# A change to a kernel

A Trainium2 kernel in Tile for eight cores. Each change is traced through the code before it is run; then its result is given, and at the end why.

## The inputs

From the reference program:

~~~python
D_MODEL = 1024
BATCH = 1
SEQ = 512
DEPTH = 2
CHUNK = 64
HEAD_DIM = 64
A_HEADS = 8
A_LEFT_CHUNKS = 8
A_BAND = (A_LEFT_CHUNKS + 1) * CHUNK
REL_CLIP = 128
A_WIDTH = A_HEADS * HEAD_DIM
B_HEADS = 8
B_KV_HEADS = 2
B_WINDOW = 128
B_LEFT_CHUNKS = B_WINDOW // CHUNK - 1
B_BAND = (B_LEFT_CHUNKS + 1) * CHUNK
B_WIDTH = B_HEADS * HEAD_DIM
B_KV_WIDTH = B_KV_HEADS * HEAD_DIM
N_BRANCHES = 2
IN_COLS = 3 * A_WIDTH + B_WIDTH + 2 * B_KV_WIDTH + N_BRANCHES * D_MODEL
D_FF = 2816
N_EXPERTS = 8
TOP_K = 2
D_FF_EXPERT = 1408
N_DENSE = (DEPTH + 1) // 2
N_MOE = DEPTH // 2
EPS = 1e-6
NEG_INF = -1e30
kernel_name = "hybrid_chunk_relpos_swa_sink_moe"
_drawn_inputs = setup_float32
def setup_float32(seed: int = 0) -> dict:
    key = jax.random.key(0)
    ks = jax.random.split(key, 20)
    def nrm(k, shape, scale):
        return jax.random.normal(k, shape, jnp.float32) * scale
    return {
        "x": nrm(ks[0], (BATCH, SEQ, D_MODEL), 1.0),
        "norm_mix": 1.0 + nrm(ks[1], (DEPTH, D_MODEL), 0.05),
        "w_in": nrm(ks[2], (DEPTH, D_MODEL, IN_COLS), D_MODEL ** -0.5),
        "b_gate": nrm(ks[3], (DEPTH, N_BRANCHES * D_MODEL), 0.1),
        "rel_bias": nrm(ks[4], (DEPTH, A_HEADS, 2 * REL_CLIP + 1), 0.1),
        "sinks": nrm(ks[5], (DEPTH, B_HEADS), 0.5),
        "w_branch_a": nrm(ks[6], (DEPTH, A_WIDTH, D_MODEL), A_WIDTH ** -0.5),
        "w_branch_b": nrm(ks[7], (DEPTH, B_WIDTH, D_MODEL), B_WIDTH ** -0.5),
        "w_out": nrm(ks[8], (DEPTH, D_MODEL, D_MODEL), D_MODEL ** -0.5),
        "norm_ffn": 1.0 + nrm(ks[9], (DEPTH, D_MODEL), 0.05),
        "ffn_w_gate": nrm(ks[10], (N_DENSE, D_MODEL, D_FF), D_MODEL ** -0.5),
        "ffn_w_up": nrm(ks[11], (N_DENSE, D_MODEL, D_FF), D_MODEL ** -0.5),
        "ffn_w_down": nrm(ks[12], (N_DENSE, D_FF, D_MODEL), D_FF ** -0.5),
        "w_router": nrm(ks[13], (N_MOE, D_MODEL, N_EXPERTS), D_MODEL ** -0.5),
        "moe_w_gate": nrm(ks[14], (N_MOE, N_EXPERTS, D_MODEL, D_FF_EXPERT), D_MODEL ** -0.5),
        "moe_w_up": nrm(ks[15], (N_MOE, N_EXPERTS, D_MODEL, D_FF_EXPERT), D_MODEL ** -0.5),
        "moe_w_down": nrm(ks[16], (N_MOE, N_EXPERTS, D_FF_EXPERT, D_MODEL), D_FF_EXPERT ** -0.5),
        "norm_final": 1.0 + nrm(ks[17], (D_MODEL,), 0.05),
    }
def setup_float32(seed=0):
    import zlib
    import numpy as np
    out = dict(_drawn_inputs(seed))
    spreads = {}
    factors = {'b_gate': 3.989, 'rel_bias': 2.921, 'sinks': 3.804}
    for name, (base, spread) in spreads.items():
        noise = np.random.default_rng([zlib.crc32(name.encode()), seed]).standard_normal(out[name].shape)
        drawn = base * np.exp(spread * noise) if base else spread * noise
        out[name] = __import__('jax').numpy.asarray(drawn.astype(out[name].dtype))
    for name, factor in factors.items():
        out[name] = (out[name] * factor).astype(out[name].dtype)
    return out
def setup_inputs():
    return {k: jnp.asarray(v).astype(jnp.bfloat16) for k, v in setup_float32(0).items()}
~~~

## The kernel

This version passes the check below. Lines that stand in the diff are not repeated here, as marked.

~~~python
from concourse import mybir, bass
from concourse.masks import make_identity
from concourse.kernels.custom_comms.mesh import tile_mesh_allgather_device, tile_mesh_alltoall_device
BF = mybir.dt.bfloat16
F16 = mybir.dt.float16
F32 = mybir.dt.float32
ACT = mybir.ActivationFunctionType
OP = mybir.AluOpType
AX = mybir.AxisListType
G = [list(range(8))]
W8 = ("core_a", "core_b", "hbm")
C = 160
EPS = 1e-6
NEG = -1e30
def input_shard_spec():
    return {
        "x": (None, W8, None),
        "rel_bias": (None, W8, None),
        "sinks": (None, W8),
        "ffn_w_gate": (None, None, W8),
        "ffn_w_up": (None, None, W8),
        "ffn_w_down": (None, W8, None),
        "moe_w_gate": (None, W8, None, None),
        "moe_w_up": (None, W8, None, None),
        "moe_w_down": (None, W8, None, None),
    }
def kernel(tc, ins, outs):
    nc = tc.nc
    pe, dve, act, pool, sp = nc.tensor, nc.vector, nc.scalar, nc.gpsimd, nc.sync
    with tc.sbuf_pool(name="wts", bufs=1) as wp, tc.sbuf_pool(name="cst", bufs=1) as cp, \
            tc.sbuf_pool(name="wrk", bufs=1) as sb, tc.psum_pool(name="ps", bufs=8) as pp, \
# ... lines 32 to 40 stand in the diff
        act.dma_start(out=gstg[32:40], in_=ins["norm_final"].rearrange("(k p) -> k p", p=128))
        sp.dma_start(out=gstg[40:44], in_=ins["b_gate"].rearrange("l (b r) -> (l b) r", b=2)[:, bass.ds(pid * 128, 128)])
        wqk, wv, wgt, wab, wo = [], [], [], [], []
        NOSYNC = mybir.DependencyInfo(mybir.DependencyClass.NoSync, mybir.DependencyReason.DATA)
        SYNC = mybir.DependencyInfo(mybir.DependencyClass.Sync, mybir.DependencyReason.DATA)
        hist = []
# ... lines 47 to 54 stand in the diff
                tc.add_manual_dep(d.ins, anchor[0].ins.name, SYNC, reason="window")
                anchor[0] = None
            hist.append(d)
        def load_qkv(l):
            wqk.append(wp.tile([128, 8, 256], BF, name=f"wqk{l}", tag="wqk"))
            wv.append(wp.tile([128, 8, 128], BF, name=f"wv{l}", tag="wv"))
            win = ins["w_in"][l].rearrange("(k p) c -> p k c", p=128)
            for t, c0, src in (
                (wqk[l], 0, pid * 64), (wqk[l], 64, pid * 64 + 1536),
                (wqk[l], 128, pid * 64 + 512), (wqk[l], 192, (pid // 4) * 64 + 2048),
                (wv[l], 0, pid * 64 + 1024), (wv[l], 64, (pid // 4) * 64 + 2176),
            ):
                ld(t[:, :, c0:c0 + 64], win[:, :, bass.ds(src, 64)])
        def load_g(l):
            wgt.append(wp.tile([128, 8, 256], BF, name=f"wgt{l}", tag="wgt"))
            win = ins["w_in"][l].rearrange("(k p) c -> p k c", p=128)
            for b in range(2):
                for h in range(2):
                    ld(wgt[l][:, 4 * h:4 * h + 4, b * 128:(b + 1) * 128], win[:, 4 * h:4 * h + 4, bass.ds(pid * 128 + (2304 + b * 1024), 128)])
        def load_ab(l):
            wab.append(wp.tile([128, 8, 1024], BF, name=f"wab{l}", tag="wab"))
# ... lines 76 to 103 stand in the diff
            for f in range(0, 11, 2):
# ... lines 105 to 131 stand in the diff
        for l in range(2):
            dve.tensor_copy(extt[:, l, 257:384], rbt[:, l, 256:257].to_broadcast([1, 127]))
            dve.tensor_copy(crow[:, l], rbt[:, l, 256:257].to_broadcast([1, 128]))
        act.dma_start(out=ext[:].rearrange("l c -> (l c)").unsqueeze(0), in_=extt[:].rearrange("o l c -> o (l c)"))
        dT = cp.tile([128, 2, 256], BF, name="dT")
        with nc.allow_non_contiguous_dma(reason="toeplitz"):
            e = ext[:]
            src = bass.AP(tensor=e.tensor, offset=e.offset + 1, ap=[[1, 128], [384, 2], [1, 256]])
            act.dma_start(out=dT[:], in_=src)
        for l in range(2):
            dve.memset(dT[0:64, l, 0:64], NEG)
# ... lines 143 to 149 stand in the diff
        slope = cp.tile([128, 1], F32, name="slope")
        pidv = dve.partition_id()
        dve.tensor_copy(slope[:], sl8[:, bass.ds(pidv, 1)])
        bB = []
        for l in range(2):
            t = cp.tile([128, 193], BF, name=f"bB{l}")
            dve.tensor_scalar(t[:, 0:192], it2[:], slope[:], None, OP.mult)
            dve.memset(t[0:64, 128:192], NEG)
# ... lines 158 to 164 stand in the diff
        pool.iota(iop[:], [[1, 128]], base=0, channel_multiplier=-1, allow_small_or_imprecise_dtypes=True)
        ltri = cp.tile([128, 128], BF, name="ltri")
        dve.tensor_scalar(ltri[:], iop[:], 0.0, None, OP.is_gt)
        iof = cp.tile([128, 128], F32, name="iof")
        pool.iota(iof[:], [[1, 128]], base=-127, channel_multiplier=1, allow_small_or_imprecise_dtypes=True)
        jdb = cp.tile([128, 128], BF, name="jdb")
# ... lines 171 to 238 stand in the diff
                     (1, 3): (3, 0), (1, 0): (3, 193), (1, 2): (4, 0), (1, 1): (4, 193)}
            seen = set()
            def bias_mm(bk, c0, n, lhsT, rhs):
# ... lines 242 to 280 stand in the diff
            act.activation(qT[:], qps[:], ACT.Copy, scale=0.125)
            dve.tensor_copy(kT[:], kps[:])
            act.copy(vT[:], vps_[:])
            for hd, i in order:
                bk, c0, n, nn, k0 = SB[(hd, i)]
                p0 = 64 * hd
                pe.matmul(bk[:, c0:c0 + n], qT[p0:p0 + 64, 128 * i:128 * i + 128], kT[p0:p0 + 64, k0:k0 + n], start=False, stop=True, skip_group_check=True)
            v = sb.tile([128, 4, 128], F16, name="v")
            vps = psum((128, 4, 128), F16)
            for t in range(4):
# ... lines 291 to 311 stand in the diff
                dve.tensor_reduce(nmx[:], bk[:, c0:c0 + nn], AX.X, OP.max, negate=True)
                P = sb.tile([128, 512], F16, name="P", bufs=4)
                sm = sb.tile([128, 1], F32, name="sm", bufs=8)
                e = act.activation(P[:, 0:nn], bk[:, c0:c0 + nn], ACT.Exp, bias=nmx[:], accum_out=sm[:])
# ... lines 316 to 322 stand in the diff
                pt = psum()
                PT = sb.tile([128, 512], F16, name="PT", bufs=3)
                blocks = []
                if hd == 1 and i > 0:
                    pe.matmul(pt[64:128, 0:128], P[:, 0:64], dg[:], start=True, stop=True, skip_group_check=True)
                    pe.matmul(pt[:, 128:256], P[:, 64:192], dg[:], start=True, stop=True, skip_group_check=True)
                    if eng is act:
                        act.copy(PT[64:128, 0:128], pt[64:128, 0:128])
                        act.copy(PT[:, 128:256], pt[:, 128:256])
                    else:
                        dve.tensor_copy(PT[64:128, 0:128], pt[64:128, 0:128])
                        dve.tensor_copy(PT[:, 128:256], pt[:, 128:256])
                    blocks = [(i - 1, 64, 0), (i, 0, 128)]
                else:
                    for j in range(n // 128):
                        pe.matmul(pt[:, j * 128:(j + 1) * 128], P[:, j * 128:(j + 1) * 128], dg[:], start=True, stop=True, skip_group_check=True)
                        blocks.append((j, 0, j * 128))
                    if eng is act:
                        act.copy(PT[:, 0:n], pt[:, 0:n])
                    else:
                        dve.tensor_copy(PT[:, 0:n], pt[:, 0:n])
                return PT, blocks
            def pv(hd, i, PT, blocks):
                p0 = 64 * hd
                for x_, (vt, r0, c) in enumerate(blocks):
# ... lines 348 to 379 stand in the diff
                dve.scalar_tensor_tensor(t1[:], gg[:, 4 * c:4 * c + 4, 1], 1.0, psb[:], OP.add, OP.mult)
# ... lines 381 to 394 stand in the diff
                    for k in range(4):
                        for j in range(4):
                            pe.matmul(po[jh][:, j], wo[l][:, 4 * c + k, (4 * jh + j) * 128:(4 * jh + j + 1) * 128], mT[c][:, k],
                                      start=(c == 0 and k == 0 and j == 0), stop=(c == 1 and k == 3), skip_group_check=True)
            xn = []
            for c in range(2):
# ... lines 401 to 466 stand in the diff
        i8 = sb.tile([64, 8], mybir.dt.uint32, name="i8")
        dve.max_with_indices(m8[:], i8[:], lg[:])
# ... lines 469 to 480 stand in the diff
        dve.tensor_scalar(cb2[:], ite[:], i8f[:, 1:2], w2[:, 1:2], OP.is_equal, OP.mult)
        cb = sb.tile([64, 8], F32, name="cb")
# ... lines 483 to 488 stand in the diff
        msh = sb.tile([128, 4], BF, name="msh")
        dve.memset(msh[:, 0:1], 0.0)
        dve.tensor_copy(msh[:, 1:2], mk[:, 0:1])
        dve.tensor_tensor(msh[:, 2:3], msh[:, 1:2], mk[:, 1:2], OP.add)
        dve.tensor_tensor(msh[:, 3:4], msh[:, 2:3], mk[:, 2:3], OP.add)
        pps = psum((128, 4))
        pe.matmul(pps[:], ltri[:], mk[:], start=True, stop=False)
        pe.matmul(pps[:], ones[:], msh[:], start=False, stop=True)
        posm = sb.tile([128, 4], F32, name="posm")
        dve.scalar_tensor_tensor(posm[:], mk[:], -1000.0, pps[:], OP.mult, OP.add)
        S = sb.tile([128, 4, 256], F16, name="S")
# ... lines 500 to 505 stand in the diff
            for k in range(k0, k0 + kn):
                for a in range(4):
                    m = pe.matmul(ps[:, k - k0], hG[k // 4][:, a, (k % 4) * 128:(k % 4 + 1) * 128], S[:, a, 0:C], start=(a == 0), stop=(a == 3))
                    first = first or m
            if k0 % 4 == 0:
                dve.tensor_copy(hg[:, k0:k0 + kn], ps[:])
            else:
                act.copy(hg[:, k0:k0 + kn], ps[:])
        anchor[0] = first
        md = load_md()
        dgw = sb.tile([128, 4, 128], F16, name="dgw")
        for a in range(4):
            dve.tensor_scalar(dgw[:, a], idh[:], cwv[:, a:a + 1], None, OP.mult)
        STw = sb.tile([128, 2, 512], F16, name="STw")
        for s in range(2):
            ps = psum()
# ... lines 522 to 528 stand in the diff
            for b, w in ((0, mg), (1, mu)):
# ... lines 530 to 537 stand in the diff
            for f in range(11):
                pe.matmul(ps[:], aM[:, f, 0:128], md[:, f, h * 512:(h + 1) * 512], start=(f == 0), stop=(f == 10))
            if h == 0:
                dve.tensor_copy(ys[:, 0:512], ps[:])
            else:
                act.copy(ys[:, 512:1024], ps[:])
        ys2 = sb.tile([128, 512], F16, name="ys2")
        ps4 = [psum() for _ in range(4)]
        for f2 in range(6):
            for h in range(2):
                for fp in range(2):
                    f = 2 * f2 + fp
                    if f < 11:
                        g = 2 * h + fp
                        pe.matmul(ps4[g][32 * g:32 * g + 32], aM[:, f, 128:160], md[:, f, h * 512:(h + 1) * 512], start=(f < 2), stop=(f >= 9), skip_group_check=True)
        for g in range(4):
            if g % 2:
                dve.tensor_copy(ys2[32 * g:32 * g + 32], ps4[g][32 * g:32 * g + 32])
            else:
                act.copy(ys2[32 * g:32 * g + 32], ps4[g][32 * g:32 * g + 32])
        def partm(j, ps):
            h = j // 4
# ... lines 560 to 573 stand in the diff
            sp.dma_start(out=ov[h], in_=og[64 * h:64 * h + 64])
~~~

## The check

Each version is built for the chip and then run in the instruction-level simulator with its race detector on. The run must end, and the outputs must be finite and agree with the reference within bounds. A version can fail by a data race, a semaphore race, a deadlock, NaN or inf, wrong values, a read of memory that it has not written, or a refusal by the build. The simulator fills memory that was never written with NaN and refuses most reads of bytes that still belong to an earlier tile. Tile gives a tile its slot at its first write; tiles of one tag take their slots in the order in which the code first writes them, while other ready work may be reordered; a deadlock over slots is found when the kernel is built.

## Change 1, to the kernel above

~~~diff
--- before.py
+++ after.py
@@ -32,9 +32,11 @@
             tc.tile_pool(name="dr", bufs=1, space=bass.MemoryType.DRAM) as dp:
         def psum(shape=(128, 512), dt=F32):
             return pp.tile(list(shape), dt, name="ps", tag="ps")
+        LNEXP = "natural_log_exp_and_others"
+        pid = sp.partition_id()
         xs = cp.tile([64, 1024], BF, name="xs")
-        sp.dma_start(out=xs[:], in_=ins["x"][0])
-        pid = sp.partition_id()
+        act.dma_start(out=xs[:], in_=ins["x"][0])
+        act.preload_act_table_set(LNEXP)
         gstg = cp.tile([44, 128], BF, name="gstg")
         act.dma_start(out=gstg[0:16], in_=ins["norm_mix"].rearrange("l (k p) -> (l k) p", p=128))
         act.dma_start(out=gstg[16:32], in_=ins["norm_ffn"].rearrange("l (k p) -> (l k) p", p=128))
@@ -47,8 +49,8 @@
         anchor = [None]
         def ld(out, in_):
             d = sp.dma_start(out=out, in_=in_)
-            if len(hist) >= 2:
-                tc.add_manual_dep(d.ins, hist[-2].ins.name, SYNC, reason="pace")
+            if len(hist) >= 3:
+                tc.add_manual_dep(d.ins, hist[-3].ins.name, SYNC, reason="pace")
             if hist:
                 tc.add_manual_dep(d.ins, hist[-1].ins.name, NOSYNC, reason="order")
             if anchor[0] is not None:
@@ -76,28 +78,30 @@
             for h in range(4):
                 for b, n in ((0, "w_branch_a"), (1, "w_branch_b")):
                     ld(wab[l][64 * b:64 * b + 64, 2 * h:2 * h + 2], ins[n][l].rearrange("(r p) d -> p r d", p=64)[:, 2 * h:2 * h + 2])
-        def load_o(l):
-            wo.append(wp.tile([128, 8, 1024], BF, name=f"wo{l}", tag="wo"))
-            for h in range(4):
-                ld(wo[l][:, 2 * h:2 * h + 2], ins["w_out"][l].rearrange("(k p) d -> p k d", p=128)[:, 2 * h:2 * h + 2])
-        def load_ffn():
-            ffw = wp.tile([128, 11 * 1024], BF, name="ffw", tag="ffmd")
-            fg = ffw[:, 0:2816].rearrange("p (k c) -> p k c", k=8)
-            fu = ffw[:, 2816:5632].rearrange("p (k c) -> p k c", k=8)
-            fd = ffw[:, 5632:8704].rearrange("p (k c) -> p k c", k=3)
+        def load_o(l, hs):
+            if len(wo) <= l:
+                wo.append(wp.tile([128, 8, 1024], BF, name=f"wo{l}", tag="wo"))
+            for h in hs:
+                ld(wo[l][:, h:h + 1], ins["w_out"][l].rearrange("(k p) d -> p k d", p=128)[:, h:h + 1])
+        ffw = wp.tile([128, 11 * 1024], BF, name="ffw", tag="ffmd")
+        fg = ffw[:, 0:2816].rearrange("p (k c) -> p k c", k=8)
+        fu = ffw[:, 2816:5632].rearrange("p (k c) -> p k c", k=8)
+        fd = ffw[:, 5632:8704].rearrange("p (k c) -> p k c", k=3)
+        def load_fgu():
             for h in range(2):
                 for t, n in ((fg, "ffn_w_gate"), (fu, "ffn_w_up")):
                     ld(t[:, 4 * h:4 * h + 4], ins[n][0].rearrange("(k p) c -> p k c", p=128)[:, 4 * h:4 * h + 4])
-            ld(fd[:, 0:2], ins["ffn_w_down"][0, 0:256].rearrange("(f p) d -> p f d", p=128))
+        def load_fd():
+            ld(fd[:, 0:1], ins["ffn_w_down"][0, 0:128].rearrange("(f p) d -> p f d", p=128))
+            ld(fd[:, 1:2], ins["ffn_w_down"][0, 128:256].rearrange("(f p) d -> p f d", p=128))
             ld(fd[0:96, 2], ins["ffn_w_down"][0, 256:352])
-            return fg, fu, fd
-        moew = {}
+        mg = wp.tile([128, 8, 1408], BF, name="mg")
+        mu = wp.tile([128, 8, 1408], BF, name="mu")
         def load_gu(ch):
-            for n, t in (("moe_w_gate", "mg"), ("moe_w_up", "mu")):
-                if t not in moew:
-                    moew[t] = wp.tile([128, 8, 1408], BF, name=t)
+            for n, t in (("moe_w_gate", mg), ("moe_w_up", mu)):
                 a, b = ((0, 256), (256, 512), (512, 768), (768, 1024), (1024, 1408))[ch]
-                ld(moew[t][:, :, a:b], ins[n][0, 0].rearrange("(k p) c -> p k c", p=128)[:, :, a:b])
+                for h in range(2):
+                    ld(t[:, 4 * h:4 * h + 4, a:b], ins[n][0, 0].rearrange("(k p) c -> p k c", p=128)[:, 4 * h:4 * h + 4, a:b])
         def load_md():
             md = wp.tile([128, 11, 1024], BF, name="md", tag="ffmd")
             mdv = ins["moe_w_down"][0, 0].rearrange("(k p) c -> p k c", p=128)
@@ -105,27 +109,92 @@
                 ld(md[:, f:f + 2], mdv[:, f:f + 2]) if f < 10 else ld(md[:, 10:11], mdv[:, 10:11])
             return md
         load_qkv(0)
+        idb = cp.tile([128, 128], BF, name="idb")
+        make_identity(nc, idb[:])
+        ones = cp.tile([128, 128], BF, name="ones")
+        dve.memset(ones[:], 1.0)
+        epst = cp.tile([128, 1], F32, name="epst")
+        dve.memset(epst[:], EPS)
+        wz = cp.tile([128, 512], BF, name="wz")
+        dve.memset(wz[:], 0.0)
+        def warm(n, cols=512):
+            if n:
+                ps = psum()
+                for _ in range(n):
+                    pe.matmul(ps[:, 0:cols], ones[:], wz[:, 0:cols], start=True, stop=True, skip_group_check=True)
+        xT = [sb.tile([128, 4, 64], F32, name=f"xT{c}", bufs=2) for c in range(2)]
+        xps = psum((128, 8, 64), BF)
+        for k in range(8):
+            pe.transpose(xps[:, k], xs[:, k * 128:(k + 1) * 128], idb[0:64, 0:64])
+        for c in range(2):
+            dve.tensor_copy(xT[c][:], xps[:, 4 * c:4 * c + 4])
+        gps = psum((128, 44), BF)
+        pe.transpose(gps[:], gstg[:], idb[0:44, 0:44])
+        gn = cp.tile([128, 44], F32, name="gn")
+        dve.tensor_copy(gn[:], gps[:])
+        bh = cp.tile([128, 4], F32, name="bh")
+        dve.tensor_scalar(bh[:], gps[:, 40:44], 0.5, None, OP.mult)
+        def rms(xh, gi, tok=False, w=(0, 0, 0)):
+            warm(w[0])
+            ps = psum((128, 64))
+            xg, sqs = [], []
+            for c in range(2):
+                sq = sb.tile([128, 4, 64], BF, name="sq", bufs=2)
+                act.activation(sq[:], xh[c][:], ACT.Square)
+                sqs.append(sq)
+                for k in range(4):
+                    pe.matmul(ps[:], ones[:], sq[:, k], start=(c == 0 and k == 0), stop=(c == 1 and k == 3))
+                warm(w[1 + c])
+            ln = sb.tile([128, 64], F32, name="ln")
+            act.activation(ln[:], ps[:], ACT.Ln, bias=epst[:], scale=1.0 / 1024)
+            rb = sb.tile([128, 64], F32, name="rb")
+            last = act.activation(rb[:], ln[:], ACT.Exp, scale=-0.5)
+            for c in range(2):
+                t = sb.tile([128, 4, 64], F32, name="xg", bufs=2)
+                dve.tensor_tensor(t[:], xh[c][:], gn[:, gi * 8 + 4 * c:gi * 8 + 4 * c + 4].unsqueeze(2).to_broadcast([128, 4, 64]), OP.mult)
+                xg.append(t)
+            hT = [sb.tile([128, 4, 64], F16, name="hT", bufs=2) for c in range(2)]
+            for c in range(4):
+                dve.tensor_tensor(hT[c // 2][:, 2 * (c % 2):2 * (c % 2) + 2], xg[c // 2][:, 2 * (c % 2):2 * (c % 2) + 2], rb[:].unsqueeze(1).to_broadcast([128, 2, 64]), OP.mult)
+            if not tok:
+                return hT, last
+            p1 = psum((64, 1))
+            for c in range(2):
+                for k in range(4):
+                    pe.matmul(p1[:], sqs[c][:, k], ones[:, 0:1], start=(c == 0 and k == 0), stop=(c == 1 and k == 3))
+            l1 = sb.tile([64, 1], F32, name="l1")
+            act.activation(l1[:], p1[:], ACT.Ln, bias=epst[0:64], scale=1.0 / 1024)
+            r1 = sb.tile([64, 1], F32, name="r1")
+            act.activation(r1[:], l1[:], ACT.Exp, scale=-0.5)
+            return hT, last, xg, r1
+        def xchg(pairs, pat, a2a=False, sizes=None):
+            with tc.collective(replica_groups=G, shared_outs=[p[0] for p in pairs], sems=len(pairs)) as cc:
+                for i, p in enumerate(pairs):
+                    d, s_ = p[0], p[1]
+                    kw = {"rearrange" if a2a else "repeat": pat}
+                    inc = cc.remote_dma_broadcast_einops(d, s_, remote_sem=cc.sems[i], sizes=sizes, **kw)
+                    cc.wait_inc(cc.sems[i], inc, acquire=[d])
+        def gather_h(hT):
+            hA = [sb.tile([128, 8, 2, 64], F16, name=f"hA{c}") for c in range(4)]
+            xchg([(hA[c][:].rearrange("p r k t -> p r (k t)"), hT[c // 2][:, 2 * (c % 2):2 * (c % 2) + 2].rearrange("p k t -> p (k t)")) for c in range(4)], "R p f -> S p R f")
+            return hA
+        def r8(ap):
+            return ap.rearrange("p (r t) -> p r t", r=8)
+        def table(name, after):
+            pl = act.preload_act_table_set(name)
+            tc.add_manual_dep(pl.ins, after.ins.name, NOSYNC, reason="table")
+        hT, e_ = rms(xT, 0)
+        table("exp_and_others", e_)
+        hA0 = gather_h(hT)
         rbt = cp.tile([1, 2, 257], BF, name="rbt")
         act.dma_start(out=rbt[:], in_=ins["rel_bias"].rearrange("l o c -> o l c"))
         ext = dp.tile([2, 384], BF, name="ext")
         snk = cp.tile([128, 2], BF, name="snk")
         act.dma_start(out=snk[:], in_=ins["sinks"].rearrange("l o -> o l").to_broadcast([128, 2]))
-        wr = cp.tile([128, 8, 8], BF, name="wr")
-        act.dma_start(out=wr[:], in_=ins["w_router"][0].rearrange("(k p) e -> p k e", p=128))
-        idb = cp.tile([128, 128], BF, name="idb")
-        make_identity(nc, idb[:])
         idh = cp.tile([128, 128], F16, name="idh")
         dve.tensor_copy(idh[:], idb[:])
-        idf = cp.tile([64, 64], F32, name="idf")
-        dve.tensor_copy(idf[:], idb[0:64, 0:64])
-        onf = cp.tile([64, 128], F32, name="onf")
-        dve.memset(onf[:], 1.0)
-        ones = cp.tile([128, 128], BF, name="ones")
-        dve.memset(ones[:], 1.0)
         onesr = cp.tile([1, 256], BF, name="onesr")
         dve.memset(onesr[:], 1.0)
-        mhalf = cp.tile([64, 1], F32, name="mhalf")
-        dve.memset(mhalf[:], -0.5)
         crow = cp.tile([1, 2, 128], BF, name="crow")
         extt = cp.tile([1, 2, 384], BF, name="extt")
         dve.tensor_copy(extt[:, :, 0:257], rbt[:])
@@ -143,7 +212,8 @@
         it = cp.tile([128, 192], F32, name="it")
         pool.iota(it[:], [[-1, 192]], base=64, channel_multiplier=1, allow_small_or_imprecise_dtypes=True)
         it2 = cp.tile([128, 192], F32, name="it2")
-        act.activation(it2[:], it[:], ACT.Abs)
+        dve.tensor_scalar(it2[:], it[:], -1.0, None, OP.mult)
+        dve.tensor_tensor(it2[:], it2[:], it[:], OP.max)
         sl8 = cp.tile([128, 8], F32, name="sl8")
         for h in range(8):
             dve.memset(sl8[:, h:h + 1], -(2.0 ** -(h + 1)))
@@ -158,7 +228,7 @@
             dve.memset(t[64:128, 0:64], NEG)
             dve.tensor_copy(t[:, 192:193], snk[:, l:l + 1])
             bB.append(t)
-        itc = cp.tile([128, 256], F32, name="itc")
+        itc = cp.tile([128, 256], F16, name="itc")
         pool.iota(itc[:, 0:128], [[1, 128]], base=-1000, channel_multiplier=0, allow_small_or_imprecise_dtypes=True)
         pool.iota(itc[:, 128:256].rearrange("p (g c) -> p g c", g=4), [[0, 4], [1, 32]], base=-872, channel_multiplier=0, allow_small_or_imprecise_dtypes=True)
         iop = cp.tile([128, 128], F32, name="iop")
@@ -171,68 +241,7 @@
         dve.tensor_scalar(jdb[:], iof[:], 0.0, None, OP.is_equal)
         ite = cp.tile([64, 8], F32, name="ite")
         pool.iota(ite[:], [[1, 8]], base=0, channel_multiplier=0, allow_small_or_imprecise_dtypes=True)
-        wr32 = cp.tile([128, 8, 8], F32, name="wr32")
-        dve.tensor_copy(wr32[:], wr[:])
-        gps = psum((128, 44), BF)
-        pe.transpose(gps[:], gstg[:], idb[0:44, 0:44])
-        gn = cp.tile([128, 44], F32, name="gn")
-        dve.tensor_copy(gn[:], gps[:])
-        bh = cp.tile([128, 4], F32, name="bh")
-        dve.tensor_scalar(bh[:], gps[:, 40:44], 0.5, None, OP.mult)
-        xT = [sb.tile([128, 4, 64], F32, name=f"xT{c}", bufs=2) for c in range(2)]
-        xps = psum((128, 8, 64), BF)
-        for k in range(8):
-            pe.transpose(xps[:, k], xs[:, k * 128:(k + 1) * 128], idb[0:64, 0:64])
-        for c in range(2):
-            dve.tensor_copy(xT[c][:], xps[:, 4 * c:4 * c + 4])
-        def rms(xh, gi, f32=False):
-            ps = psum((64, 1))
-            xg = []
-            for c in range(2):
-                sq = sb.tile([128, 4, 64], BF, name="sq", bufs=2)
-                act.activation(sq[:], xh[c][:], ACT.Square)
-                for k in range(4):
-                    pe.matmul(ps[:], sq[:, k], ones[:, 0:1], start=(c == 0 and k == 0), stop=(c == 1 and k == 3))
-            ms = sb.tile([64, 1], F32, name="ms")
-            dve.tensor_scalar(ms[:], ps[:], 1.0 / 1024, EPS, OP.mult, OP.add)
-            for c in range(2):
-                t = sb.tile([128, 4, 64], F32, name="xg", bufs=2)
-                dve.tensor_tensor(t[:], xh[c][:], gn[:, gi * 8 + 4 * c:gi * 8 + 4 * c + 4].unsqueeze(2).to_broadcast([128, 4, 64]), OP.mult)
-                xg.append(t)
-            rstd = sb.tile([64, 1], F32, name="rstd")
-            pool.tensor_tensor(rstd[:], ms[:], mhalf[:], OP.pow)
-            dgr = sb.tile([64, 64], F32, name="dgr")
-            dve.tensor_scalar(dgr[:], idf[:], rstd[:], None, OP.mult)
-            rps = psum((128, 64))
-            pe.matmul(rps[:], onf[:], dgr[:], start=True, stop=True)
-            rb = rps[:].unsqueeze(1).to_broadcast([128, 4, 64])
-            hT, h32 = [], []
-            for c in range(2):
-                h = sb.tile([128, 4, 64], F16, name="hT", bufs=2)
-                dve.tensor_tensor(h[:], xg[c][:], rb, OP.mult)
-                hT.append(h)
-            if not f32:
-                return hT
-            for c in range(2):
-                h = sb.tile([128, 4, 64], F32, name="h32", bufs=2)
-                dve.tensor_tensor(h[:], xg[c][:], rb, OP.mult)
-                h32.append(h)
-            return hT, h32
-        def xchg(pairs, pat, a2a=False, sizes=None):
-            with tc.collective(replica_groups=G, shared_outs=[d for d, _ in pairs], sems=len(pairs)) as cc:
-                for i, (d, s_) in enumerate(pairs):
-                    kw = {"rearrange": pat} if a2a else {"repeat": pat}
-                    inc = cc.remote_dma_broadcast_einops(d, s_, remote_sem=cc.sems[i], sizes=sizes, **kw)
-                    cc.wait_inc(cc.sems[i], inc, acquire=[d])
-        def gather_h(hT):
-            hA = [sb.tile([128, 8, 4, 64], F16, name=f"hA{c}") for c in range(2)]
-            xchg([(hA[c][:].rearrange("p r k t -> p r (k t)"), hT[c][:].rearrange("p k t -> p (k t)")) for c in range(2)], "R p f -> S p R f")
-            return hA
-        def r8(ap):
-            return ap.rearrange("p (r t) -> p r t", r=8)
-        def mixer(l, xT):
-            hT = rms(xT, l)
-            hA = gather_h(hT)
+        def mixer(l, xT, hA):
             SB = {}
             bank = [psum() for _ in range(5)]
             place = {(0, 3): (0, 0), (0, 2): (1, 0), (0, 0): (1, 384), (0, 1): (2, 0),
@@ -242,39 +251,35 @@
                 pe.matmul(bank[bk][:, c0:c0 + n], lhsT, rhs, start=bk not in seen, stop=False, skip_group_check=True)
                 seen.add(bk)
             order = [(0, 3), (1, 3), (0, 2), (1, 2), (0, 1), (1, 1), (0, 0), (1, 0)]
-            for hd, i in order:
-                bk, c0 = place[(hd, i)]
-                if hd == 0:
-                    n = 128 * (i + 1)
-                    if i >= 2:
-                        bias_mm(bk, c0, 128 * (i - 1), crow[:, l], onesr[:, 0:128 * (i - 1)])
-                    if i >= 1:
-                        bias_mm(bk, c0 + 128 * (i - 1), 128, dT[:, l, 128:256], jdb[:])
-                    bias_mm(bk, c0 + 128 * i, 128, dT[:, l, 0:128], jdb[:])
-                    SB[(hd, i)] = (bank[bk], c0, n, n, 0)
-                else:
-                    n = 128 if i == 0 else 192
-                    bias_mm(bk, c0, n + 1, idb[:], bB[l][:, 192 - n:193])
-                    SB[(hd, i)] = (bank[bk], c0, n, n + 1, 0 if i == 0 else 128 * i - 64)
+            def biases():
+                for hd, i in order:
+                    bk, c0 = place[(hd, i)]
+                    if hd == 0:
+                        n = 128 * (i + 1)
+                        if i >= 2:
+                            bias_mm(bk, c0, 128 * (i - 1), crow[:, l], onesr[:, 0:128 * (i - 1)])
+                        if i >= 1:
+                            bias_mm(bk, c0 + 128 * (i - 1), 128, dT[:, l, 128:256], jdb[:])
+                        bias_mm(bk, c0 + 128 * i, 128, dT[:, l, 0:128], jdb[:])
+                        SB[(hd, i)] = (bank[bk], c0, n, n, 0)
+                    else:
+                        n = 128 if i == 0 else 192
+                        bias_mm(bk, c0, n + 1, idb[:], bB[l][:, 192 - n:193])
+                        SB[(hd, i)] = (bank[bk], c0, n, n + 1, 0 if i == 0 else 128 * i - 64)
+            if l == 1:
+                biases()
             qps, kps, vps_ = psum(), psum(), psum()
-            first = None
-            for c in range(2):
+            for c in range(4):
                 for ps, w in ((qps, wqk[l][:, :, 0:128]), (kps, wqk[l][:, :, 128:256]), (vps_, wv[l][:, :, 0:128])):
-                    for k in range(4):
-                        m = pe.matmul(r8(ps[:]), w[:, 4 * c + k], hA[c][:, :, k], start=(c == 0 and k == 0), stop=(c == 1 and k == 3))
-                        if first is None:
-                            first = m
-            anchor[0] = first
+                    for k in range(2):
+                        m = pe.matmul(r8(ps[:]), w[:, 2 * c + k], hA[c][:, :, k], start=(c == 0 and k == 0), stop=(c == 3 and k == 1))
+                if c == 3:
+                    anchor[0] = m
+            load_g(l)
+            load_ab(l)
+            load_o(l, range(0, 4))
             if l == 0:
-                load_g(0)
-                load_ab(0)
-                load_o(0)
-            else:
-                load_g(1)
-                load_ab(1)
-                load_o(1)
-                load_gu(0)
-                load_gu(1)
+                biases()
             qT = sb.tile([128, 512], F16, name="qT")
             kT = sb.tile([128, 512], F16, name="kT")
             vT = sb.tile([128, 512], F16, name="vT")
@@ -291,21 +296,18 @@
                 pe.transpose(vps[:, t], vT[:, t * 128:(t + 1) * 128], idh[:])
             act.copy(v[:], vps[:])
             gT = sb.tile([128, 8, 2, 64], F16, name="gT")
-            gps = []
-            for b in range(2):
-                ps = psum()
-                for c in range(2):
-                    for k in range(4):
-                        pe.matmul(r8(ps[:]), wgt[l][:, 4 * c + k, b * 128:(b + 1) * 128], hA[c][:, :, k], start=(c == 0 and k == 0), stop=(c == 1 and k == 3))
-                gps.append(ps)
             gg = sb.tile([128, 8, 2, 64], F16, name="gg")
-            def gate_out():
-                for b in range(2):
-                    act.activation(gT[:, :, b], r8(gps[b][:]), ACT.Tanh, bias=bh[:, 2 * l + b:2 * l + b + 1], scale=0.5)
-                xchg([(gg[:].rearrange("p r b t -> p r (b t)"), gT[:].rearrange("p r b t -> p r (b t)"))], "R P S F -> S P R F", a2a=True)
+            gps = [None, None]
+            def gate_mm(z):
+                b, c = z // 4, z % 4
+                if c == 0:
+                    gps[b] = psum()
+                for k in range(2):
+                    pe.matmul(r8(gps[b][:]), wgt[l][:, 2 * c + k, b * 128:(b + 1) * 128], hA[c][:, :, k], start=(c == 0 and k == 0), stop=(c == 3 and k == 1))
+            def gate_act(b):
+                return act.activation(gT[:, :, b], r8(gps[b][:]), ACT.Tanh, bias=bh[:, 2 * l + b:2 * l + b + 1], scale=0.5)
             yps = psum()
             y = sb.tile([128, 8, 64], F16, name="y")
-            PTs = {}
             def soft(hd, i):
                 bk, c0, n, nn, k0 = SB[(hd, i)]
                 nmx = sb.tile([128, 1], F32, name="nmx", bufs=8)
@@ -316,7 +318,7 @@
                 rs = sb.tile([128, 1], F32, name="rs", bufs=8)
                 dve.reciprocal(rs[:], sm[:])
                 dg = sb.tile([128, 128], F16, name="dg", bufs=4)
-                dve.tensor_scalar(dg[:], idh[:], rs[:], None, OP.mult)
+                pool.tensor_scalar(dg[:], idh[:], rs[:], None, OP.mult)
                 return P, dg, e
             def trans(hd, i, P, dg, eng):
                 bk, c0, n, nn, k0 = SB[(hd, i)]
@@ -348,32 +350,37 @@
                     pe.matmul(yps[p0:p0 + 64, 128 * i:128 * i + 128], v[r0:128, vt, p0:p0 + 64], PT[r0:128, c:c + 128],
                               start=(x_ == 0), stop=(x_ == len(blocks) - 1), skip_group_check=True)
                 if hd == 1:
-                    dve.tensor_copy(y[:, 2 * i:2 * i + 2].rearrange("p s t -> p (s t)"), yps[:, 128 * i:128 * i + 128])
+                    return dve.tensor_copy(y[:, 2 * i:2 * i + 2].rearrange("p s t -> p (s t)"), yps[:, 128 * i:128 * i + 128])
             st, tr = {}, {}
-            last = None
             for z in range(len(order) + 2):
                 if z < len(order):
                     st[z] = soft(*order[z])
-                    last = st[z][2]
-                if z == 3:
-                    gate_out()
+                    gate_mm(z)
+                if z == 5:
+                    gate_act(0)
                 if 1 <= z <= len(order):
                     tr[z - 1] = trans(*order[z - 1], st[z - 1][0], st[z - 1][1], act if (z % 2) else dve)
+                if z == 8:
+                    g_ = gate_act(1)
                 if z >= 2:
-                    pv(*order[z - 2], *tr[z - 2])
-            pl = act.preload_act_table(ACT.Silu)
-            tc.add_manual_dep(pl.ins, last.ins.name, NOSYNC, reason="table")
+                    yl = pv(*order[z - 2], *tr[z - 2])
+            table(LNEXP, g_)
             yg = sb.tile([128, 8, 64], F16, name="yg")
-            xchg([(yg[:], y[:])], "R P S F -> S P R F", a2a=True)
+            xchg([(yg[:], y[:]), (gg[:].rearrange("p r b t -> p r (b t)"), gT[:].rearrange("p r b t -> p r (b t)"))], "R P S F -> S P R F", a2a=True)
+            anchor[0] = yl
+            load_o(l, range(4, 8))
+            if l == 0:
+                load_fgu()
+            else:
+                load_gu(3)
+                load_gu(4)
             mT = []
-            first = None
             for c in range(2):
                 psa, psb = psum((128, 4, 64)), psum((128, 4, 64))
                 for j in range(4):
                     for r in range(8):
                         for b, ps in ((0, psa), (1, psb)):
-                            m = pe.matmul(ps[:, j], wab[l][64 * b:64 * b + 64, r, (4 * c + j) * 128:(4 * c + j + 1) * 128], yg[64 * b:64 * b + 64, r], start=(r == 0), stop=(r == 7))
-                            first = first or m
+                            pe.matmul(ps[:, j], wab[l][64 * b:64 * b + 64, r, (4 * c + j) * 128:(4 * c + j + 1) * 128], yg[64 * b:64 * b + 64, r], start=(r == 0), stop=(r == 7))
                 t0 = sb.tile([128, 4, 64], F32, name="t0", bufs=2)
                 t1 = sb.tile([128, 4, 64], F32, name="t1", bufs=2)
                 dve.scalar_tensor_tensor(t0[:], gg[:, 4 * c:4 * c + 4, 0], 1.0, psa[:], OP.add, OP.mult)
@@ -381,14 +388,6 @@
                 m_ = sb.tile([128, 4, 64], F16, name="mT", bufs=2)
                 dve.tensor_tensor(m_[:], t0[:], t1[:], OP.add)
                 mT.append(m_)
-            anchor[0] = first
-            ret = None
-            if l == 0:
-                ret = load_ffn()
-            else:
-                load_gu(2)
-                load_gu(3)
-                load_gu(4)
             po = [psum((128, 4, 64)) for _ in range(2)]
             for c in range(2):
                 for jh in range(2):
@@ -401,66 +400,69 @@
                 x_ = sb.tile([128, 4, 64], F32, name=f"xT{c}", bufs=2)
                 dve.scalar_tensor_tensor(x_[:], po[c][:], 0.5, xT[c][:], OP.mult, OP.add)
                 xn.append(x_)
-            return xn, ret
+            return xn
+        CH = ((0, 4), (4, 2), (6, 2))
         def scatter_sum(part, xT):
-            snd = [sb.tile([128, 8, 4, 64], F16, name=f"snd{c}") for c in range(2)]
-            rc = [sb.tile([128, 8, 256], F16, name=f"rc{c}") for c in range(2)]
-            for j in range(8):
-                ps = psum()
-                part(j, ps)
-                dst, srcp = snd[j // 4][:, :, j % 4], ps[:].rearrange("p (s t) -> p s t", s=8)
-                if j % 2 == 0:
-                    act.copy(dst, srcp)
-                else:
-                    dve.tensor_copy(dst, srcp)
-            xchg([(rc[c][:], snd[c][:].rearrange("p s j t -> p s (j t)")) for c in range(2)], "R P S F -> S P R F", a2a=True)
-            xn = []
-            for c in range(2):
-                ps = psum((128, 4, 64))
+            snd = [sb.tile([128, 8, n, 64], F16, name=f"snd{c}") for c, (j0, n) in enumerate(CH)]
+            rc = [sb.tile([128, 8, n * 64], F16, name=f"rc{c}") for c, (j0, n) in enumerate(CH)]
+            for c, (j0, n) in enumerate(CH):
+                for j in range(j0, j0 + n):
+                    ps = psum()
+                    part(j, ps)
+                    dst, srcp = snd[c][:, :, j - j0], ps[:].rearrange("p (s t) -> p s t", s=8)
+                    if j % 2 == 0:
+                        act.copy(dst, srcp)
+                    else:
+                        dve.tensor_copy(dst, srcp)
+            xchg([(rc[c][:], snd[c][:].rearrange("p s j t -> p s (j t)")) for c in range(len(CH))], "R P S F -> S P R F", a2a=True)
+            xn = [sb.tile([128, 4, 64], F32, name=f"xT{c}", bufs=2) for c in range(2)]
+            for c, (j0, n) in enumerate(CH):
+                ps = psum((128, n, 64))
                 for r in range(8):
                     pe.matmul(ps[:].rearrange("p k t -> p (k t)"), idh[:], rc[c][:, r], start=(r == 0), stop=(r == 7))
-                x_ = sb.tile([128, 4, 64], F32, name=f"xT{c}", bufs=2)
-                dve.tensor_tensor(x_[:], ps[:], xT[c][:], OP.add)
-                xn.append(x_)
+                a = j0 % 4
+                dve.tensor_tensor(xn[j0 // 4][:, a:a + n], ps[:], xT[j0 // 4][:, a:a + n], OP.add)
             return xn
-        xT, (fg, fu, fd) = mixer(0, xT)
-        hT = rms(xT, 2)
+        xT = mixer(0, xT, hA0)
+        wr = cp.tile([128, 8, 8], BF, name="wr")
+        ld(wr[:], ins["w_router"][0].rearrange("(k p) e -> p k e", p=128))
+        wr32 = cp.tile([128, 8, 8], F32, name="wr32")
+        hT, e_ = rms(xT, 2, w=(2, 2, 2))
+        table("silu_and_others", e_)
         hA = gather_h(hT)
+        warm(6)
         aT = sb.tile([128, 3, 512], F16, name="aT")
         FT = ((0, 128), (1, 128), (2, 96))
         pgu = {(f, b): psum() for f, m in FT for b in range(2)}
-        first = None
-        for c in range(2):
+        for c in range(4):
             for f, m in FT:
                 for b, w in ((0, fg), (1, fu)):
-                    for k in range(4):
-                        mm = pe.matmul(r8(pgu[f, b][0:m]), w[:, 4 * c + k, f * 128:f * 128 + m], hA[c][:, :, k], start=(c == 0 and k == 0), stop=(c == 1 and k == 3))
-                        first = first or mm
-        anchor[0] = first
+                    for k in range(2):
+                        mm = pe.matmul(r8(pgu[f, b][0:m]), w[:, 2 * c + k, f * 128:f * 128 + m], hA[c][:, :, k], start=(c == 0 and k == 0), stop=(c == 3 and k == 1))
+            if c == 2:
+                anchor[0] = mm
+        load_fd()
         load_qkv(1)
+        load_gu(0)
+        load_gu(1)
         for f, m in FT:
             sg = sb.tile([128, 512], F16, name="sg", bufs=2)
             a_ = act.activation(sg[0:m], pgu[f, 0][0:m], ACT.Silu)
             dve.tensor_tensor(aT[0:m, f], pgu[f, 1][0:m], sg[0:m], OP.mult)
-        pl = act.preload_act_table(ACT.Exp)
-        tc.add_manual_dep(pl.ins, a_.ins.name, NOSYNC, reason="table")
+        table(LNEXP, a_)
+        dve.tensor_copy(wr32[:], wr[:])
         def part(j, ps):
             for f, m in FT:
                 pe.matmul(ps[:], fd[0:m, f, j * 128:(j + 1) * 128], aT[0:m, f], start=(f == 0), stop=(f == 2))
         xT = scatter_sum(part, xT)
-        xT, _ = mixer(1, xT)
-        hT, h32 = rms(xT, 3, f32=True)
-        htk = [sb.tile([64, 512], F16, name=f"htk{c}") for c in range(2)]
-        for c in range(2):
-            hps = psum((64, 512), F16)
-            for k in range(4):
-                pe.transpose(hps[:, k * 128:(k + 1) * 128], hT[c][:, k], idh[:])
-            act.copy(htk[c][:], hps[:])
-        hG = [sb.tile([128, 4, 512], F16, name=f"hA{c}") for c in range(2)]
-        xchg([(hG[c][:], htk[c][:]) for c in range(2)], "R (a b) f -> S (R b) a f", sizes={"b": 16, "a": 4})
+        hT, e_ = rms(xT, 1, w=(0, 2, 2))
+        table("exp_and_others", e_)
+        hA = gather_h(hT)
+        xT = mixer(1, xT, hA)
+        hT, e_, xg, r1 = rms(xT, 3, tok=True, w=(2, 2, 0))
         lps = psum((64, 8))
         for k in range(8):
-            pe.matmul(lps[:], h32[k // 4][:, k % 4], wr32[:, k], start=(k == 0), stop=(k == 7))
+            pe.matmul(lps[:], xg[k // 4][:, k % 4], wr32[:, k], start=(k == 0), stop=(k == 7))
         lg = sb.tile([64, 8], F32, name="lg")
         dve.tensor_copy(lg[:], lps[:])
         m8 = sb.tile([64, 8], F32, name="m8")
@@ -469,12 +471,15 @@
         i8f = sb.tile([64, 8], F32, name="i8f")
         dve.tensor_copy(i8f[:], i8[:])
         df = sb.tile([64, 1], F32, name="df")
-        dve.tensor_tensor(df[:], m8[:, 0:1], m8[:, 1:2], OP.subtract)
-        th = sb.tile([64, 1], F32, name="th")
-        act.activation(th[:], df[:], ACT.Tanh, scale=0.5)
+        dve.tensor_tensor(df[:], m8[:, 1:2], m8[:, 0:1], OP.subtract)
         w2 = sb.tile([64, 2], F32, name="w2")
-        dve.tensor_scalar(w2[:, 0:1], th[:], 0.5, 0.5, OP.mult, OP.add)
-        dve.tensor_scalar(w2[:, 1:2], th[:], -0.5, 0.5, OP.mult, OP.add)
+        ex = sb.tile([64, 1], F32, name="ex")
+        e_ = act.activation(ex[:], df[:], ACT.Exp, scale=r1[:])
+        table("silu_and_others", e_)
+        den = sb.tile([64, 1], F32, name="den")
+        dve.tensor_scalar(den[:], ex[:], 1.0, None, OP.add)
+        dve.reciprocal(w2[:, 0:1], den[:])
+        dve.tensor_tensor(w2[:, 1:2], ex[:], w2[:, 0:1], OP.mult)
         cb1 = sb.tile([64, 8], F32, name="cb1")
         dve.tensor_scalar(cb1[:], ite[:], i8f[:, 0:1], w2[:, 0:1], OP.is_equal, OP.mult)
         cb2 = sb.tile([64, 8], F32, name="cb2")
@@ -483,6 +488,17 @@
         dve.tensor_tensor(cb[:], cb1[:], cb2[:], OP.add)
         cw = sb.tile([128, 4, 1], F32, name="cw")
         xchg([(cw[:], cb[:].unsqueeze(2))], "R (a b) S f -> S (R b) a f", a2a=True, sizes={"b": 16, "a": 4})
+        htk = [sb.tile([64, 512], F16, name=f"htk{c}") for c in range(2)]
+        for c in range(2):
+            hps = psum((64, 512), F16)
+            for k in range(4):
+                pe.transpose(hps[:, k * 128:(k + 1) * 128], hT[c][:, k], idh[:])
+            if c:
+                act.copy(htk[c][:], hps[:])
+            else:
+                dve.tensor_copy(htk[c][:], hps[:])
+        hG = [sb.tile([128, 4, 512], F16, name=f"hG{c}") for c in range(2)]
+        xchg([(hG[c][:], htk[c][:]) for c in range(2)], "R (a b) f -> S (R b) a f", sizes={"b": 16, "a": 4})
         mk = sb.tile([128, 4], BF, name="mk")
         cwv = cw[:].rearrange("p a o -> p (a o)")
         dve.tensor_scalar(mk[:], cwv, 0.0, None, OP.is_gt)
@@ -500,6 +516,7 @@
         for a in range(4):
             dve.tensor_scalar(S[:, a], itc[:], posm[:, a:a + 1], None, OP.is_equal)
         hg = sb.tile([128, 8, C], F16, name="hg")
+        warm(8)
         first = None
         for k0, kn in ((0, 2), (2, 2), (4, 2), (6, 2)):
             ps = psum((128, 2, C))
@@ -522,7 +539,6 @@
             for a in range(4):
                 pe.matmul(ps[:, a * 128:(a + 1) * 128], S[:, a, s * 128:s * 128 + 128], dgw[:, a], start=True, stop=True, skip_group_check=True)
             dve.tensor_copy(STw[:, s].rearrange("p (s a b) -> p a s b", a=4, b=16), ps[:].rearrange("p (a s b) -> p a s b", a=4, b=16))
-        mg, mu = moew["mg"], moew["mu"]
         aM = sb.tile([128, 11, C], F16, name="aM")
         for f in range(11):
             ps = psum((128, 2, C))
@@ -530,8 +546,9 @@
                 for k in range(8):
                     pe.matmul(ps[:, b], w[:, k, f * 128:(f + 1) * 128], hg[:, k], start=(k == 0), stop=(k == 7))
             sg = sb.tile([128, 512], F16, name="sg", bufs=2)
-            act.activation(sg[:, 0:C], ps[:, 0], ACT.Silu)
+            a_ = act.activation(sg[:, 0:C], ps[:, 0], ACT.Silu)
             dve.tensor_tensor(aM[:, f], ps[:, 1], sg[:, 0:C], OP.mult)
+        table(LNEXP, a_)
         ys = sb.tile([128, 1024], F16, name="ys")
         for h in range(2):
             ps = psum()
@@ -560,14 +577,14 @@
             pe.matmul(ps[:], ys[:, j * 128:(j + 1) * 128], STw[:, 0], start=True, stop=False)
             pe.matmul(ps[:], ys2[64 * h:64 * h + 64, (j % 4) * 128:(j % 4 + 1) * 128], STw[64 * h:64 * h + 64, 1], start=False, stop=True)
         xT = scatter_sum(partm, xT)
-        fT = rms(xT, 4)
+        fT, _ = rms(xT, 4, w=(0, 2, 2))
         ops = psum((128, 512), F32)
         for k in range(8):
             h = k // 4
             pe.matmul(ops[64 * h:64 * h + 64, (k % 4) * 128:(k % 4 + 1) * 128], fT[k // 4][:, k % 4], idh[:], start=True, stop=True, skip_group_check=True)
         fo = sb.tile([128, 512], BF, name="fo")
         dve.tensor_copy(fo[:], ops[:])
-        og = sb.tile([128, 8, 512], BF, name="og", tag="hA0")
+        og = sb.tile([128, 8, 512], BF, name="og", tag="og")
         xchg([(og[:], fo[:])], "R p f -> S p R f")
         ov = outs[0][0].rearrange("(r t) (h f) -> h t r f", r=8, h=2)
         for h in range(2):
~~~

### Trace

1. The hunks in order.
   - The `x` load moves to the act queue, and `preload_act_table_set` appears.
   - `ld` paces on `hist[-3]` instead of `hist[-2]`.
   - `load_o` takes a list of row blocks. `ffw`, `mg` and `mu` are made at the top. `load_ffn` splits into `load_fgu` and `load_fd`. `load_gu(ch)` splits each column chunk by k halves.
   - `rms` becomes Ln then Exp on `[128,64]`, with `warm` matmuls on `wz`. `hA` becomes four `[128,8,2,64]` tiles.
   - `it2` is built by DVE, and `itc` becomes F16.
   - In the mixer, biases may follow the projections, gate matmuls are interleaved, `dg` moves to pool, and one exchange carries y and gates.
   - Load calls move between mixer and FFN. `scatter_sum` uses three pieces.
   - Router weights come from Exp. `hG` and `og` get their own tags.

2. `act.dma_start(out=xs[:], ...)`, then `pe.transpose(xps[:, k], xs[...], idb[0:64, 0:64])`. Is `idb` written first? `make_identity(nc, idb[:])` now stands above the transposes, and its old place is removed. `ones`, `epst` and `wz` are each filled by a `memset` before `warm` or `rms`. Closed by those lines.

3. The new `rms` puts 8 matmuls in one group on `ps[128,64]`: start at c=0,k=0 and stop at c=1,k=3. Does `warm` in between clear that group's bits? `warm` takes its own `psum()` tile, and PSUM tiles are padded to a bank. The Trainium skill's PSUM page limits a first-matmul clear to the 2 KiB bank it writes, so the sum survives. `Ln` with scale 1/1024 and bias EPS, then `Exp` with -0.5, gives (ms+eps)^-0.5. Correct.

4. The `hA` indices. Tile c holds k of 2c and 2c+1, taken from `hT[c//2][:, 2*(c%2):...]`. For c=0 that is hT[0] 0:2; for c=3 it is hT[1] 2:4. The consumers use `w[:, 2*c+k]` with `hA[c][:, :, k]`, so the last trip is weight row block 7. Start at c=0,k=0; stop at c=3,k=1. All 8 blocks are covered once.

5. PSUM tiles in the mixer, with 8 slots. Five banks plus qps, kps and vps_ make 8. `vps` needs a slot, which is free once `qps` has been copied to `qT`. For l=0 the biases are first written after the q/k/v matmuls. `yps` and the two gate tiles follow; gate 0 is first written in trip z=0. Is there a cycle?
   - Before soft(0), the five banks and `vps` occupy 6. Gate 0 makes 7 at most once `vps` is copied out, `pt` and `yps` come next, and gate 1 is first written at z=4.
   - `bank[0]` is freed after the soft of (0,3), bank 3 after (1,3) and (1,0), bank 1 after (0,2) and (0,0), bank 2 after (0,1), bank 4 after (1,2) and (1,1).
   - At z=1 the live tiles are banks 1 to 4, gate 0 and `pt`. `yps` joins at z=2, giving 7, with a second `pt` as the eighth.
   - At z=4 gate 1 needs a slot. The `pt` tiles drain by copies that need nothing from gate 1. Bank 2's last reader is soft(0,1), called earlier in the same trip, so bank 2 is released too.
   - Gate 0 ends with c=3 at z=3 and is read at z=5.
   No wait comes back on itself.

6. `pool.tensor_scalar(dg[:], idh[:], rs[:], ...)`: all three operands are in `sb` or `cp`, which are SBUF. Pool may not touch PSUM and does not here. Legal.

7. `itc` in F16 holds integers -1000 to -873 and -872 to -841. F16 holds integers exactly to 2048, so `is_equal` against `posm` still matches. Closed.

8. Router. `lps` uses `xg` without r1, and r1 is positive, so the order of experts is kept. `ex = exp(r1*(m2-m1))`, w = 1/(1+ex) and ex/(1+ex). This equals the former tanh form.

9. `scatter_sum`: CH (0,4), (4,2), (6,2). For the last, a = 6 % 4 = 2 and `xn[1][:, 2:4]` is written; c=1 writes 0:2 and c=0 writes `xn[0][:, 0:4]`. Complete.

10. The load calls. `load_o(l, range(0,4))` and `range(4,8)` cover 8 row blocks. `load_fgu` is called at l=0; `load_fd` before `part`. `wr` is loaded with `ld` before `wr32` is copied.

11. Now the chunks of `load_gu`. The table is (0,256), (256,512), (512,768), (768,1024), (1024,1408).
    - The removed calls were `load_gu(0)`, `load_gu(1)` in one mixer hunk and `load_gu(2)`, `load_gu(3)`, `load_gu(4)` in another.
    - The added calls are `load_gu(0)` and `load_gu(1)` after `load_qkv(1)`, and `load_gu(3)`, `load_gu(4)` in the `else` of the mixer.
    Who writes chunk 2? No added line does. Unprinted lines are unchanged by the diff, and the passing version issued chunk 2 in the printed line that is removed. So the printed lines leave `mg[:, :, 512:768]` and `mu[:, :, 512:768]` with no writer.

12. Who reads those columns? `for f in range(11)`: `pe.matmul(ps[:, b], w[:, k, f * 128:(f + 1) * 128], hg[:, k], ...)`.
    - f=0 reads 0:128, chunk 0.
    - f=3 reads 384:512, chunk 1.
    - f=4 reads 512:640 and f=5 reads 640:768, both in chunk 2.
    - f=6 reads 768:896, chunk 3.
    - f=10 reads 1280:1408, chunk 4.
    `mg` and `mu` each have one slot under their own name in `wp`, with no earlier occupant, so those bytes are 8 × 256 × 2 = 4096 per partition per tile that nothing ever wrote. The tile has a slot through chunk 0, so the build can go on. At f=4 the first matmul loads never-written bytes, which the simulator fills with NaN; from there `aM`, `ys` and the output would be NaN.

13. Space. New tags: `hG` 2 × 4096, `og` 8192, `hA` 4 × 2048, against the former 8192 + 4096: a growth of 12,288. Added up, `wp` is 110,592, `wrk` about 96,992 and `cst` about 13,920, together 221,504 bytes, below the 224 KiB (229,376) of active SBUF. The Trainium skill's SBUF page sets aside 16 KiB of that for the SWDGE descriptor ring, which would leave 212,992. words kept: Every printed DMA is issued from sp or act, the remote DMAs of `xchg` apart, and how much this builder reserves is not printed. This remains a possible earlier refusal, not an established one.

14. Weighing. Slots, groups, indices and operands close. Step 12 is met on every schedule, since no order of instructions supplies a missing load. The forecast is a failure by reading expert-weight columns 512 to 767 that were never loaded; a refusal for space is the lesser alternative.

Verdict before the run: it reads memory that it has not written, or goes out of bounds (chance of passing: 3 in 100).

### Result

The version was refused by the build.

~~~text
ValueError: Not enough space for pool "wrk" with 94.71875 kb per partition, max_allocated=0 in MemoryType.SB. There was 86.25 kb per partition left
Pool allocated at kernel.py:36
~~~

## Trying a fix

The message says `wrk` needs 94.71875 KiB where 86.25 are left, so 8.46875 KiB (8,672 bytes) are missing. Step 13 raised this refusal but left it open. `wts` takes 108 KiB. The change gave `hG` two 4,096-byte tags and `og` an 8,192-byte tag, where all had shared the `hA` tags: 12,288 bytes more. Returning them to `hA0` and `hA1` saves only 8,192, since `hA` has four tiles. Putting `hG0` and `og` in `hA0` and `hG1` in the equal-sized `rc0` saves 10,240 and keeps the four-way gather. Both slots are idle then, and each already held a collective's destination. Step 12's missing chunk 2 is a second fault: `load_gu(2)` belongs before `load_gu(3)`.

~~~diff
--- before.py
+++ after.py
@@ -373,4 +373,5 @@
                 load_fgu()
             else:
+                load_gu(2)
                 load_gu(3)
                 load_gu(4)
@@ -498,5 +499,5 @@
             else:
                 dve.tensor_copy(htk[c][:], hps[:])
-        hG = [sb.tile([128, 4, 512], F16, name=f"hG{c}") for c in range(2)]
+        hG = [sb.tile([128, 4, 512], F16, name=f"hG{c}", tag=("hA0", "rc0")[c]) for c in range(2)]
         xchg([(hG[c][:], htk[c][:]) for c in range(2)], "R (a b) f -> S (R b) a f", sizes={"b": 16, "a": 4})
         mk = sb.tile([128, 4], BF, name="mk")
@@ -585,5 +586,5 @@
         fo = sb.tile([128, 512], BF, name="fo")
         dve.tensor_copy(fo[:], ops[:])
-        og = sb.tile([128, 8, 512], BF, name="og", tag="og")
+        og = sb.tile([128, 8, 512], BF, name="og", tag="hA0")
         xchg([(og[:], fo[:])], "R p f -> S p R f")
         ov = outs[0][0].rearrange("(r t) (h f) -> h t r f", r=8, h=2)
~~~

`wrk` falls by 10 KiB to 84.71875, below 86.25. `hG0` waits for layer 1's gate matmuls, `hG1` for the first `scatter_sum`, and the later `rc0` and `og` for the `hg` matmuls; every such reader comes earlier, so no wait returns on itself. All columns of `mg` and `mu` gain a writer. The refusal hid every later fault, so a race or a PSUM slot cycle could still show, but steps 3 to 10 found none. A pass is likelier than not. Chance of passing: 77 in 100.

The patched version passed the check.

The run confirms that the patched version fits and meets the check's bounds. It was not run on a chip. It does not prove any single line, since the space edits and `load_gu(2)` ran together. The patch cures both faults. It gives up separate slots: `hG0` waits for layer 1's last readers of `hA[0]`, and `og` for the readers of `hG0`. The code shows `snd0`, also 4,096 bytes, as another slot for one `hG` tile.

## Why change 1 failed

Without `offset=`, tiles with different tags do not share slots, a tag's slot is sized to its largest tile, and a pool's tags together must fit in what the other pools leave. The message gives that bound for `wrk`; the 208 KiB behind it matches the Trainium skill's SBUF page. Before the change, `og` carried `tag="hA0"` and `hG` the names `hA{c}`. So `hG` needed no space of its own, and `og` only widened the `hA0` slot from 4,096 to 8,192 bytes.

The second fault has its own rule: each byte that a matmul reads needs a writer, and a tile's slot, once given at the first write, fills none of the others.

On a chip. The build refuses this version, so no program exists and nothing reaches a chip.

The trace in hindsight. Step 13 went wrong. Its "`wrk` about 96,992" is exactly the size that the message names, and its 110,592 for `wp` recounts correctly. It then compared 221,504 with 229,376 and set the page's usable figure aside because "Every printed DMA is issued from sp or act". The SBUF page's size table subtracts the 16 KiB scratch without that condition, so about 212,800 bytes are usable. The step's own total exceeds that by about 8,700, so the refusal followed before the run. Counted from 212,992, the message implies 14,080 bytes outside `wts` and `wrk`, 160 more than the step's 13,920 for `cst`; what takes those 160 bytes is not printed.

Step 14 then ranked a read during the run above a refusal by the build, which comes earlier.

Step 12 holds for the printed code: no printed call loads chunk 2, while f=4 and f=5 read it. No run shows that fault by itself, because the refusal came first and the patched version supplies the load.

To carry over. When a change renames tiles or drops a shared tag, add up the pools against the usable 208 KiB, not the active 224 KiB, whichever queues issue the DMAs. A total above it is a build refusal, and ranks before any fault of the run.
